# A change to a kernel

A Trainium2 kernel in Tile. Each change is traced through the code before it is run; then its result is given, and at the end why.

## The inputs

From the reference program:

~~~python
D_MODEL = 2048
BATCH = 1
SEQ = 512
DEPTH = 1
CTX_LEN = 256
GRID_W = 64
D_MIX = D_MODEL
GLA_HEADS = 4
GLA_DK = 128
GLA_DV = 256
GLA_KW = GLA_HEADS * GLA_DK
GLA_VW = GLA_HEADS * GLA_DV
GATE_RANK = 16
GATE_NORM = 16.0
CHUNK = 64
CONV_W = D_MIX - GLA_VW
CONV_K = 3
FFN_HIDDEN = -(-8 * D_MODEL // (3 * 256)) * 256
IN_COLS = 2 * GLA_KW + 2 * GLA_VW + 2 * GATE_RANK + 3 * CONV_W
EPS = 1e-6
kernel_name = "hymba_style_gla_shortconv_flow_block"
_drawn_inputs = setup_inputs
def setup_inputs(seed: int = 0) -> dict:
    key = jax.random.key(seed)
    ks = jax.random.split(key, 24)
    nrm = lambda k, shape, s: jax.random.normal(k, shape, jnp.float32) * s
    D, L = D_MODEL, DEPTH
    return {
        "x": nrm(ks[0], (BATCH, SEQ, D), 1.0),
        "c": nrm(ks[1], (BATCH, D), 1.0),
        "ctx": nrm(ks[2], (BATCH, CTX_LEN, D), 1.0),
        "c_ctx": nrm(ks[3], (D,), 1.0),
        "w_mod": nrm(ks[4], (L, D, 6 * D), 0.5 * D ** -0.5),
        "b_mod": nrm(ks[5], (L, 6 * D), 0.01),
        "norm1_g": 1.0 + nrm(ks[6], (L, D), 0.05),
        "norm2_g": 1.0 + nrm(ks[7], (L, D), 0.05),
        "w_in": nrm(ks[8], (L, D, IN_COLS), D ** -0.5),
        "w_gate_f": nrm(ks[9], (L, GATE_RANK, GLA_KW), GATE_RANK ** -0.5),
        "b_gate_f": nrm(ks[10], (L, GLA_KW), 0.1),
        "w_gate_b": nrm(ks[11], (L, GATE_RANK, GLA_KW), GATE_RANK ** -0.5),
        "b_gate_b": nrm(ks[12], (L, GLA_KW), 0.1),
        "gla_norm_g": 1.0 + nrm(ks[13], (L, GLA_DV), 0.05),
        "conv_w": nrm(ks[14], (L, CONV_K, CONV_W), CONV_K ** -0.5),
        "w_out": nrm(ks[15], (L, D_MIX, D), D_MIX ** -0.5),
        "w_ffn_gate": nrm(ks[16], (L, D, FFN_HIDDEN), D ** -0.5),
        "w_ffn_up": nrm(ks[17], (L, D, FFN_HIDDEN), D ** -0.5),
        "w_ffn_down": nrm(ks[18], (L, FFN_HIDDEN, D), FFN_HIDDEN ** -0.5),
        "final_g": 1.0 + nrm(ks[19], (D,), 0.05),
    }
def setup_inputs(seed=0):
    import zlib
    import numpy as np
    out = dict(_drawn_inputs(seed))
    spreads = {}
    factors = {'ctx': 3.25,
     'c_ctx': 4.959,
     'b_mod': 3.826,
     'norm2_g': 3.762,
     'w_gate_f': 3.641,
     'b_gate_f': 8.0,
     'w_gate_b': 3.18,
     'b_gate_b': 8.0,
     'gla_norm_g': 7.403}
    for name, (base, spread) in spreads.items():
        noise = np.random.default_rng([zlib.crc32(name.encode()), seed]).standard_normal(out[name].shape)
        drawn = base * np.exp(spread * noise) if base else spread * noise
        out[name] = __import__('jax').numpy.asarray(drawn.astype(out[name].dtype))
    for name, factor in factors.items():
        out[name] = (out[name] * factor).astype(out[name].dtype)
    return out
~~~

## The kernel

This version passes the check below. Parts that the changes do not touch are left out, as marked.

~~~python
from contextlib import ExitStack
import concourse.bass as bass
import concourse.tile as tile
from concourse import mybir
from concourse._compat import with_exitstack
F32 = mybir.dt.float32
F32R = mybir.dt.float32r
U8 = mybir.dt.uint8
AF = mybir.ActivationFunctionType
ALU = mybir.AluOpType
P = 128
D = 2048
KD = D // P
SEQ = 512
CTX = 256
NX = SEQ // P
NCT = CTX // P
HEADS = 4
DK = 128
DV = 256
CHUNK = 64
GRID_W = 64
CONV_T = 8
FFN = 5632
HT = FFN // P
HALF = SEQ // 2
NB = 512
NBD = D // NB
NPU = FFN // NB
GROUPS = (8, 8, 6)
MIX1, MIX2 = (8, 9, 10, 11, 0, 1, 2, 3), (12, 13, 4, 5, 14, 15, 6, 7)
EPS = 1e-6
GATE_NORM = 16.0
QSCALE = DK ** -0.5
C_G1, C_G2, C_BMOD, C_GLA, C_CONV = 0, 16, 32, 128, 130
NCOLS = 154
B_ID, B_ONE = range(2)
B_TRIF, B_TRIB, B_SUFF, B_SUFB, B_MF, B_MB, B_ONE16, B_SELX, B_SELC = range(9)
NID, NBLK = 2, 9
S_SEL, S_QUAD = 0, 2
NSM = 34
# ... lines 42 to 48 left out
):
    nc = tc.nc
    ALL = slice(None)
    cpool = ctx.enter_context(tc.tile_pool(name="cpool", bufs=1))
    wpool = ctx.enter_context(tc.tile_pool(name="wpool", bufs=1))
    xpool = ctx.enter_context(tc.tile_pool(name="xpool", bufs=24))
    es_ps = ExitStack()
    pspool = es_ps.enter_context(tc.tile_pool(name="pspool", bufs=1, space=bass.MemoryType.PSUM))
    es_ep = ExitStack()
    epool = es_ep.enter_context(tc.tile_pool(name="epool", bufs=1, side="right"))
    def big(dtype=F32):
        return xpool.tile([P, SEQ], dtype, tag="t", name="big")
    def hbig(dtype=F32, name="hbig"):
        return xpool.tile([P, SEQ], dtype, tag="h", name=name, bufs=32)
    def bank(name="bank"):
        return pspool.tile([P, 512], F32, tag="g", name=name, bufs=5)
    def abank(name="abank"):
        return pspool.tile([P, 512], F32, tag="a", name=name, bufs=3)
    def banks6():
        return [abank("acc6") for _ in range(3)] + [bank("acc6") for _ in range(3)]
    def mm(o, l, r, start, stop):
        nc.tensor.matmul(o, l, r, start=start, stop=stop, skip_group_check=True)
    def mm3(o, l, r, start, stop):
        mm(o, l[1], r[0], start, False)
        mm(o, l[0], r[1], False, False)
        mm(o, l[0], r[0], False, stop)
    def sl(pair, *idx):
        return pair[0][idx], pair[1][idx]
    def split(hi, lo, src, eng=None):
        nc.scalar.copy(hi, src)
        (eng or nc.vector).tensor_tensor(lo, src, hi, op=ALU.subtract)
    def split_scaled(hi, lo, src, scale):
        nc.scalar.activation(hi, src, AF.Copy, scale=scale)
        nc.vector.scalar_tensor_tensor(lo, src, scale, hi.bitcast(F32), op0=ALU.mult, op1=ALU.subtract)
    def split_shifted(hi, lo, src, shift):
        nc.scalar.activation(hi, src, AF.Identity, bias=shift)
        nc.vector.scalar_tensor_tensor(lo, src, shift, hi.bitcast(F32), op0=ALU.add, op1=ALU.subtract)
    def load_raw(src):
        n = src.shape[-1]
        r = wpool.tile([P, 1024], F32, tag="raw", name="raw", bufs=4)
        nc.sync.dma_start(r[:, :n], src)
        return r[:, :n]
    def load_w(src, k, eng=None):
        r = load_raw(src)
        n = r.shape[-1]
        hi = wpool.tile([P, 1024], F32R, tag="whi", name="whi", bufs=3)
        lo = wpool.tile([P, 1024], F32R, tag="wlo", name="wlo", bufs=3)
        split(hi[:, :n], lo[:, :n], r, eng)
        return (hi[:, :n].rearrange("p (k n) -> p k n", k=k),
                lo[:, :n].rearrange("p (k n) -> p k n", k=k))
    def tok(t, tt):
        return t[:, tt * P : tt * P + P]
    def col(i):
        return colt[:, i : i + 1]
    def rsqrt_of_sum(pool, s, scale, n):
        ms = pool.tile([P, n], F32, tag="rs_m", name="rs_m", bufs=2)
        t = pool.tile([P, n], F32, tag="rs_t", name="rs_t", bufs=2)
        r = pool.tile([P, n], F32, tag="rs_r", name="rs_r", bufs=2)
        nc.vector.tensor_scalar(ms, s, scale, EPS, op0=ALU.mult, op1=ALU.add)
        nc.scalar.activation(t, ms, AF.Sqrt)
        nc.vector.reciprocal(r, t)
        nc.vector.tensor_tensor(t, r, r, op=ALU.mult)
        nc.vector.tensor_tensor(t, t, ms, op=ALU.mult)
        nc.vector.tensor_scalar(t, t, -0.5, 1.5, op0=ALU.mult, op1=ALU.add)
        nc.vector.tensor_tensor(r, r, t, op=ALU.mult)
        return r
    def row_bcast(ps, pool, r):
        for tt in range(r.shape[-1]):
            dg = pool.tile([P, P], F32, tag="rb_d", name="rb_d", bufs=2)
            nc.vector.tensor_scalar(dg, ident, r[:, tt : tt + 1], None, op0=ALU.mult)
            mm(tok(ps, tt), ones, dg, tt == 0, True)
    cidt = cpool.tile([P, NID, P], F32, name="cidt")
    smt = cpool.tile([P, NSM], F32, name="smt")
    colt = cpool.tile([P, NCOLS], F32, name="colt")
    modacc = cpool.tile([P, 64, 2], F32, name="modacc")
    modv = cpool.tile([P, 64], F32, name="modv")
    gsc2 = cpool.tile([P, KD], F32, name="gsc2")
    cbc = epool.tile([P, D], F32, name="cbc")
    cstt = epool.tile([P, NBLK, P], F32, name="cstt")
    gatet = epool.tile([33, 2, 512], F32, name="gatet")
    lfT = epool.tile([33, SEQ + CTX], F32, name="lfT")
    maskt = epool.tile([P, 2, SEQ], U8, name="maskt")
# ... lines 131 to 134 left out
    hcpool = es_hc.enter_context(tc.tile_pool(name="hcpool", bufs=1, side="right"))
    ccolt = hcpool.tile([P, KD, 2], F32, name="ccolt")
    silsh = hcpool.tile([P, 2, KD, 32], F32, tag="lg", name="silsh")
    sil, shs = silsh[:, 0], silsh[:, 1]
    bsc1 = hcpool.tile([P, KD], F32, name="bsc1")
# ... lines 140 to 144 left out
    def mod_cols(src, c0, n):
# ... lines 146 to 160 left out
        tm = hcpool.tile([P, 512], F32, tag="tm", name="tm", bufs=1)
# ... lines 162 to 169 left out
    def scaled_chunk(i):
        if i in sc_at:
            pcs = mod_cols(wsc, i, sc_at[i])
            for c in range(sc_at[i]):
                gx = hcpool.tile([P, 2], F32, tag="gx", name="gx", bufs=4)
# ... lines 175 to 182 left out
        for n, src, acc, dst, q in ((SEQ, xt, saccx, hx, 0), (CTX, ct, saccc, hc, 1)):
            if q == 0:
                if i % 2:
                    both = wpool.tile([P, 2, n], F32R, tag="ch", name="hhl", bufs=8)
# ... lines 187 to 196 left out
            else:
                sq = hcpool.tile([P, n], F32, tag=f"sq{q}", name="sq", bufs=2)
# ... lines 199 to 203 left out
    for i in range(KD):
        if i % 2 == 0:
            wkp = load_w(wk[i // 2], 2) if i else wk0[0]
        if i + 1 < KD:
            scaled_chunk(i + 1)
# ... lines 209 to 215 left out
    for d in range(2):
        for tt in range(NX):
            nc.gpsimd.tensor_copy(maskt[:, d, tt * P : tt * P + P], cstt[:, B_MF + d, :])
    kT, kc = [], []
    for h in range(HEADS):
        kT.append(big())
        (nc.scalar.copy if h % 2 else nc.vector.tensor_copy)(kT[h], acck[h])
    for tt in range(NCT):
        kc.append(big())
        (nc.scalar.copy if tt % 2 else nc.vector.tensor_copy)(kc[tt], accc[tt])
    pss = bank("pss")
    for tt in range(NX):
        mm(pss[:, tt : tt + 1], tok(saccx, tt), onecol, tt == 0, True)
    for tt in range(NCT):
        mm(pss[:, NX + tt : NX + tt + 1], tok(saccc, tt), onecol, False, True)
    r6 = rsqrt_of_sum(hcpool, pss[:, : NX + NCT], 1.0 / D, NX + NCT)
    rbx, rbc = big(), big()[:, :CTX]
# ... lines 233 to 241 left out
    def shift_chunk(i):
        for n, h, rb, q in ((SEQ, hx[i], rbx, 0), (CTX, hc[i], rbc, 1)):
            t = hcpool.tile([P, n], F32, tag=f"sq{q}", name="ht", bufs=2)
            nc.gpsimd.tensor_tensor(t, h[0].bitcast(F32), h[1].bitcast(F32), op=ALU.add)
            nc.vector.tensor_tensor(t, t, rb, op=ALU.mult)
            sh = shs[:, i, q : q + 1]
            if q == 0:
                nc.vector.tensor_scalar(t, t, sh, None, op0=ALU.add)
                split(h[0], h[1], t)
                hraw[i] = t
            else:
                split_shifted(h[0], h[1], t, sh)
    def stat(i, tt):
        if tt < NX:
            return sl(hx[i], ALL, slice(tt * P, tt * P + P))
        return sl(hc[i], ALL, slice((tt - NX) * P, (tt - NX) * P + P))
    def lf_part(pl, i):
        j = 32 * (i % 4)
        mm(pl[j : j + 32, :], wl3[:, i, :], hraw[i], i < 4, i >= 12)
    def lf_finish(pl, a, n):
        t = hcpool.tile([P, SEQ], F32, tag="lfs", name="lfs", bufs=1)
        nc.scalar.copy(t[:, :n], pl[:, :n])
        ps = bank("ps")
        mm(ps[:32, :n], smt[:, S_QUAD : S_QUAD + 32], t[:, :n], True, True)
        nc.scalar.copy(lfT[:32, a : a + n], ps[:32, :n])
    nc.sync.dma_start(wlt, wl.rearrange("p k n -> p (k n)"))
# ... lines 268 to 284 left out
    for tt in range(NX):
        for hh in range(2):
            if tt % 2 == 0:
                vx[hh][tt // 2] = xpool.tile([P, 2, DV], F32, tag="t", name="vx")
            nc.scalar.activation(vx[hh][tt // 2][:, tt % 2, :], accv[tt][:, hh * DV : hh * DV + DV], AF.Copy,
                                 scale=r6[:, tt : tt + 1])
    for tt in range(NCT):
        vc[tt][0] = big()
        nc.vector.tensor_scalar(vc[tt][0], accv[NX + tt], r6[:, NX + tt : NX + tt + 1], None, op0=ALU.mult)
    for h in range(HEADS):
        nc.vector.tensor_tensor(kT[h], kT[h], rbx, op=ALU.mult)
    nc.sync.dma_start(cbc, crow.partition_broadcast(P))
    nc.scalar.activation(cbc, cbc, AF.Silu)
    nmod, owed = [0], [0.0]
    def mod_some(n, last):
        owed[0] += n
        while owed[0] >= 1 and nmod[0] < last:
            j = nmod[0]
            for hf in range(2):
                w = load_raw(wm2[j][:, hf * 1024 : hf * 1024 + 1024])
                nc.vector.tensor_tensor_reduce(
                    out=w, in0=w, in1=cbc[:, hf * 1024 : hf * 1024 + 1024], scale=1.0, scalar=0.0,
                    op0=ALU.mult, op1=ALU.add, accum_out=modacc[:, j, hf : hf + 1])
            nmod[0] += 1
            owed[0] -= 1
    MOD_STEP = 0.95
    def mod_finish(a, b):
        nc.vector.tensor_tensor(modv[:, a:b], modacc[:, a:b, 0], modacc[:, a:b, 1], op=ALU.add)
        nc.vector.tensor_tensor(modv[:, a:b], modv[:, a:b], colt[:, C_BMOD + 32 + a : C_BMOD + 32 + b], op=ALU.add)
    def shares(i):
        if i == 0:
            sh_t["pl"] = bank("pl")
        pl, j = sh_t["pl"], 32 * (i % 4)
        for part in range(2):
            mm(pl[j : j + 32, :CTX], wl3[:, i, :], hc[i][part].bitcast(F32), i < 4 and part == 0, i >= 12 and part == 1)
        if i % 8 == 0:
            sh_t["pb"] = bank("pb")
        pb = sh_t["pb"]
        w = load_raw((wk if i < 8 else wv[0])[i % 8]).rearrange("p (k n) -> p k n", k=2)
        for kk in range(2):
            k = 2 * (i % 8) + kk
            jj = 32 * (k % 4)
            mm(pb[jj : jj + 32, :], shs[:, k, :], w[:, kk, :], k < 4, k >= 12)
        if i % 8 == 7:
            t = hcpool.tile([P, SEQ], F32, tag="lfs", name="bs", bufs=1)
            nc.scalar.copy(t, pb)
            pbc = bank("pbc")
            mm(pbc, cstt[:, B_SELC, :], t, True, True)
            if i < 8:
                for tt in range(NCT):
# ... lines 335 to 337 left out
                for h in range(HEADS):
                    mm(pbk[:, 2 * h : 2 * h + 2], tok(t, h), selt, h == 0, True)
                bk = hcpool.tile([P, 8], F32, name="bk")
                nc.vector.tensor_copy(bk, pbk[:, :8])
                for h in range(HEADS):
                    nc.vector.tensor_scalar(kT[h], kT[h], bk[:, 2 * h : 2 * h + 1], None, op0=ALU.add)
            else:
                for tt in range(NCT):
                    nc.vector.tensor_tensor(vc[tt][0], vc[tt][0], pbc, op=ALU.add)
                pbx = bank("pbx")
                mm(pbx, cstt[:, B_SELX, :], t, True, True)
                for hh in range(2):
                    for t2 in range(2):
# ... lines 351 to 355 left out
    for i in range(KD):
# ... lines 357 to 364 left out
        elif i == 5:
            lf_finish(pl, 0, SEQ)
        else:
            for k in ((2 * i - 12, 2 * i - 11) if i < 12 else (i,)):
                shares(k)
    for tt in range(NX):
        for hh in range(2):
            if tt % 2 == 0:
                vx[2 + hh][tt // 2] = xpool.tile([P, 2, DV], F32, tag="t", name="vx")
# ... lines 374 to 378 left out
    def log_gates(pool, tag, pzs, las):
        t = pool.tile([P, 2, 512], F32, tag=tag, name="lg")
        for i in range(2):
            nc.scalar.activation(t[:, i, :], pzs[i], AF.Abs)
        nc.scalar.activation(t, t, AF.Exp, scale=-1.0)
        nc.scalar.activation(t, t, AF.Ln, bias=onecol)
        for i in range(2):
            nc.vector.scalar_tensor_tensor(las[i], pzs[i], 0.0, t[:, i, :], op0=ALU.min, op1=ALU.subtract)
    def proj_units(acc, wsrc, x, units=(0, 1), part=ALL):
        for n, u in enumerate(units):
            w = load_w(wsrc[u], 8)
            for k in range(8):
                mm3(acc[:, part], sl(w, ALL, k), sl(x[8 * u + k], ALL, part), n == 0 and k == 0, n == 1 and k == 7)
            yield
    S0 = []
    q_t = {}
    def do_q(h):
        acc = abank("acc")
        yield from proj_units(acc, wq[h], hx)
        q_t[h] = big()
        nc.scalar.activation(q_t[h], acc, AF.Copy, scale=QSCALE)
    def do_ctx():
        las, kds = [], [[], []]
        for d in range(2):
            pzs = [bank("pzs") for _ in range(NCT)]
            for tt in range(NCT):
                mm(pzs[tt], lfT[:, SEQ + tt * P : SEQ + tt * P + P], gatet[:, d, :], True, True)
            las.append([big() for _ in range(NCT)])
            log_gates(hcpool, "lg", pzs, las[d])
            yield
        for d in range(2):
            for tt in range(NCT):
                pz = bank("pz")
                whole = tt == d
                mm(pz, cstt[:, B_SUFF + d, :], las[d][tt], True, not whole)
                if whole:
                    mm(pz, one16, las[d][1 - tt], False, True)
                tag, bufs = (("sq0", 2), (("lfs", "tm")[tt], 1))[d]
                e = hcpool.tile([P, 512], F32, tag=tag, name="kdc", bufs=bufs)
                nc.scalar.activation(e, pz, AF.Exp)
                nc.vector.tensor_tensor(e, e, kc[tt], op=ALU.mult)
                kds[d].append(e)
            yield
        S0[:] = [xpool.tile([P, 2, DV], F32, tag="t", name="s0") for h in range(HEADS)]
        for d in range(2):
            for hp in range(2):
# ... lines 425 to 430 left out
                for hh in range(2):
                    nc.any.tensor_copy(S0[2 * hp + hh][:, d, :], pz[:, hh * DV : hh * DV + DV])
            yield
    mix = [None] * 16
    def do_g(h):
        for vh in range(2):
            acc = abank("acc")
            yield from proj_units(acc, wg[2 * h + vh], hx)
            t = big()
            nc.scalar.activation(t, acc, AF.Silu)
            mix[2 * h + vh] = t
    def weave(stages, fill):
        for _ in stages:
            next(fill, None)
            mod_some(MOD_STEP, 64)
        for _ in fill:
            mod_some(MOD_STEP, 64)
    weave(do_ctx(), (None for g in (do_q(0), do_q(1)) for _ in g))
    es_hc.close()
    es_g = ExitStack()
    gp = es_g.enter_context(tc.tile_pool(name="gp", bufs=1, side="right"))
    msk = []
    for d in range(2):
        t = hbig()
        nc.gpsimd.memset(t, 0.0)
        msk.append(t)
    las = [[hbig() for tt in range(NX)] for d in range(2)]
    def do_gates():
        for tt in range(NX):
            pzs = [bank("pzs") for _ in range(2)]
            for d in range(2):
                mm(pzs[d], tok(lfT, tt), gatet[:, d, :], True, True)
            log_gates(gp, "on", pzs, [las[0][tt], las[1][tt]])
            yield
    def do_gla(h):
        pk = bank("pk")
# ... lines 467 to 470 left out
        qe, kd, dec, kes = [], [], [], []
        blocks = lambda t, i: t.rearrange("p (b t) -> p b t", t=P)[:, :, i]
        for d in range(2):
            mid, far = ((P // 2 - 1, P - 1), (P // 2, 0))[d]
            pcm = bank("pcm")
            for tt in range(NX):
                mm(tok(pcm, tt), tok(las[d][tt], h), cstt[:, B_TRIF + d, :], tt == 0, True)
            e = hbig(name="qe")
            nc.scalar.activation(e, pcm, AF.Exp)
            ke = hbig(name="ke")
            nc.scalar.activation(ke, pcm, AF.Exp, scale=-1.0)
            dc = gp.tile([P, 2, NX], F32, tag=f"dec{d}", name="dc")
            nc.vector.tensor_copy(dc[:, 0, :], blocks(e, mid))
            nc.vector.tensor_tensor(dc[:, 1, :], blocks(e, mid), blocks(e, far), op=ALU.mult)
            nc.vector.tensor_tensor(e, e, q_t[h], op=ALU.mult)
            nc.vector.tensor_copy(blocks(e, mid), blocks(q_t[h], mid))
            nc.vector.tensor_tensor(ke, ke, kT[h], op=ALU.mult)
            nc.vector.tensor_copy(blocks(ke, mid), blocks(kT[h], mid))
            psf = bank("psf")
            for tt in range(NX):
                mm(tok(psf, tt), cstt[:, B_SUFF + d, :], tok(las[d][tt], h), tt == 0, True)
            kk = hbig(name="kk")
            nc.scalar.activation(kk, psf, AF.Exp)
            nc.vector.tensor_tensor(kk, kk, kn, op=ALU.mult)
            qe.append(e)
            kd.append(kk)
            dec.append(dc)
            kes.append(ke)
            yield
        for d in range(2):
            psc = bank("psc")
            for tt in range(NX):
                mm(tok(psc, tt), tok(kes[d], tt), tok(qe[d], tt), tt == 0, True)
            nc.vector.copy_predicated(msk[d], maskt[:, d, :], psc)
        sc = big()
        nc.vector.tensor_tensor(sc, msk[0], msk[1], op=ALU.add)
        po = [bank("po") for _ in range(2)]
        vpart = lambda tt: vx[h][tt // 2][:, tt % 2, :]
        opart = lambda tt: po[tt // 2][:, (tt % 2) * DV : (tt % 2) * DV + DV]
        S = [S0[h][:, 0, :], S0[h][:, 1, :]]
        for step in range(NX):
            tts = (step, NX - 1 - step)
            smid = []
            for d in range(2):
                t = gp.tile([P, DV], F32, tag=f"sm{d}", name="sm", bufs=2)
                nc.scalar.activation(t, S[d], AF.Copy, scale=dec[d][:, 0, tts[d] : tts[d] + 1])
                smid.append(t)
            if step < NX - 1:
                pd = bank("pd")
                for d in range(2):
                    mm(pd[:, d * DV : d * DV + DV], tok(kd[d], tts[d]), vpart(tts[d]), d == 0, True)
                for d in range(2):
                    sn = gp.tile([P, DV], F32, tag=f"s{d}", name="sn", bufs=2)
                    nc.vector.scalar_tensor_tensor(sn, S[d], dec[d][:, 1, tts[d] : tts[d] + 1],
                                                   pd[:, d * DV : d * DV + DV], op0=ALU.mult, op1=ALU.add)
                    S[d] = sn
            for d in range(2):
                mm(opart(tts[d]), tok(qe[d], tts[d]), smid[d], step == 0, False)
            yield
        for tt in range(NX):
            mm(opart(tt), tok(sc, tt), vpart(tt), False, tt % 2 == 1)
        on = gp.tile([P, NX, DV], F32, tag="on", name="on")
        ss = gp.tile([P, NX], F32, tag="ss", name="ss")
        for tt in range(NX):
            nc.scalar.activation(on[:, tt, :], opart(tt), AF.Square, accum_out=ss[:, tt : tt + 1])
        r = rsqrt_of_sum(gp, ss, 1.0 / DV, NX)
        for tt in range(NX):
            nc.scalar.activation(on[:, tt, :], opart(tt), AF.Copy, scale=r[:, tt : tt + 1])
        yield
        for vh in range(2):
            pt = bank("pt")
            for tt in range(NX):
                nc.tensor.transpose(tok(pt, tt), on[:, tt, vh * P : vh * P + P], ident)
            m = mix[2 * h + vh]
            nc.vector.scalar_tensor_tensor(m, pt, col(C_GLA + vh), m, op0=ALU.mult, op1=ALU.mult)
    def do_conv(c):
        acc = abank("acc")
        yield from proj_units(acc, wc[2, c], hx)
        xs = big()
        nc.scalar.copy(xs, acc)
        acc = abank("acc")
        yield from proj_units(acc, wc[1, c], hx)
        nc.vector.tensor_tensor(xs, xs, acc, op=ALU.mult)
        y = big()
        w = [col(C_CONV + j * CONV_T + c) for j in range(3)]
        nc.vector.tensor_scalar(y, xs, w[1], None, op0=ALU.mult)
        y3 = y.rearrange("p (r t) -> p r t", t=GRID_W)
        u3 = xs.rearrange("p (r t) -> p r t", t=GRID_W)
        nc.vector.scalar_tensor_tensor(y3[:, :, 1:], u3[:, :, :-1], w[0], y3[:, :, 1:], op0=ALU.mult, op1=ALU.add)
        nc.vector.scalar_tensor_tensor(y3[:, :, :-1], u3[:, :, 1:], w[2], y3[:, :, :-1], op0=ALU.mult, op1=ALU.add)
        acc = abank("acc")
        yield from proj_units(acc, wc[0, c], hx)
        nc.vector.tensor_tensor(y, y, acc, op=ALU.mult)
        mix[8 + c] = y
# ... lines 565 to 578 left out
    fpool = ctx.enter_context(tc.tile_pool(name="fpool", bufs=1, side="right", reuse_waits="tile"))
    es_ps.close()
    ps2 = ctx.enter_context(tc.tile_pool(name="ps2", bufs=8, space=bass.MemoryType.PSUM, reuse_waits="tile"))
    ctx.enter_context(tc.manual_schedule(engines={mybir.EngineType.SP}))
    A11, S1, S2, S4, S3, A12, A22 = range(7)
    def bank8(name="bank8"):
        return ps2.tile([P, 512], F32, tag="b", name=name)
    def row2k(name):
        return fpool.tile([P, NB], F32, tag="e", name=name, bufs=17)
    def new_a(nk):
        return [[None] * (nk // 2) for _ in range(7)]
    def a_unit(A, i, u, spill=()):
        if A[i][u] is None:
            A[i][u] = tuple(fpool.tile([P, 2, HALF], F32R, tag="e", name=f"a{i}{p}", bufs=17) if (i, u) in spill else
                            xpool.tile([P, 2, HALF], F32R, tag="h" if i < 4 else "t", name=f"a{i}{p}",
                                       bufs=32 if i < 4 else 24) for p in "hl")
        return A[i][u]
    def prep_a(A, pieces, order, spill=()):
        tmp = {}
        tt = nc.vector.tensor_tensor
        def put(u, sel, i, src):
            hi, lo = a_unit(A, i, u, spill)
            split(hi[:, sel, :], lo[:, sel, :], src)
        def one(i, u, sel, a11, a12, a21, a22):
            if i == S1:
                if u not in tmp:
                    tmp[u] = row2k("s").rearrange("p (k t) -> p k t", k=2)
                tt(tmp[u][:, sel, :], a21(), a22(), op=ALU.add)
            elif i == S2:
                tt(tmp[u][:, sel, :], tmp[u][:, sel, :], a11(), op=ALU.subtract)
            elif i == S4:
                tt(tmp[u][:, sel, :], a12(), tmp[u][:, sel, :], op=ALU.subtract)
            if i == S3:
                t = row2k("s3").rearrange("p (k t) -> p k t", k=2)[:, sel, :]
                tt(t, a11(), a21(), op=ALU.subtract)
                put(u, sel, i, t)
            elif i in (S1, S2, S4):
                put(u, sel, i, tmp[u][:, sel, :])
            else:
                put(u, sel, i, {A11: a11, A12: a12, A22: a22}[i]())
        for group in order:
            for piece in pieces:
                for i in group if type(group) is tuple else (group,):
                    one(i, *piece)
            yield
    ALL_STEPS = ("1", "5", "63", "7", "24")
    def seven(A, wsrc, nk, after, steps=ALL_STEPS, before={}):
        nu = nk // 2
        tt = nc.vector.tensor_tensor
        X, Y, Z, a, b = [], [], [], [None] * nu, [None] * nu
        def held(bl, u):
            r = wpool.tile([P, 2 * NB], F32, tag="ch", name="ch", bufs=8)
            nc.sync.dma_start(r, wsrc(bl, u))
            return r
        def product(i, u, r, acc, first):
            hi = wpool.tile([P, 1024], F32R, tag="whi", name="whi", bufs=3)
            lo = wpool.tile([P, 1024], F32R, tag="wlo", name="wlo", bufs=3)
            split(hi, lo, r)
            if first and u == 0:
                acc += [bank8("acc"), bank8("acc")]
            for t in range(2):
                for k in range(2):
                    mm3(acc[t], sl(A[i][u], ALL, k, slice(t * P, t * P + P)),
                        (hi[:, k * NB : k * NB + NB], lo[:, k * NB : k * NB + NB]),
                        first and u == 0 and k == 0, u == nu - 1 and k == 1)
        for step in steps:
            if step in before:
                before[step]()
            for u in range(nu):
                end = u == nu - 1
                if step == "1":
                    a[u] = held(0, u)
                    product(A11, u, a[u], X, True)
                    if end:
                        after["u1"](X)
                elif step == "5":
                    b[u] = held(1, u)
                    tt(a[u], b[u], a[u], op=ALU.subtract)
                    product(S1, u, a[u], Y, True)
                    if end:
                        after["v"](Y)
                elif step == "63":
                    d = load_raw(wsrc(3, u))
                    tt(a[u], d, a[u], op=ALU.subtract)
                    product(S2, u, a[u], X, False)
                    if end:
                        after["u2"](X)
                    product(S4, u, d, Y, False)
                    tt(b[u], d, b[u], op=ALU.subtract)
                    if end:
                        after["c12"](Y)
                elif step == "7":
                    product(S3, u, b[u], X, False)
                    if end:
                        after["u3"](X)
                else:
                    c = load_raw(wsrc(2, u))
                    if "2" in step:
                        product(A12, u, c, Z, True)
                        if end:
                            after["c11"](Z)
                    if "4" in step:
                        tt(a[u], c, a[u], op=ALU.subtract)
                        product(A22, u, a[u], X, False)
                        if end:
                            after["c21"](X)
    def sums(take, roomy=False):
        s = {}
        def copied(name):
            def f(acc):
                s[name] = [big() if roomy and name == "v" else row2k(name) for _ in range(2)]
                for t in range(2):
                    nc.scalar.copy(s[name][t], acc[t])
            return f
        def added(name, tt0, c):
            def f(acc):
                for t in range(2):
                    nc.vector.tensor_tensor(s[name][t], s[name][t], acc[t], op=ALU.add)
                    take(tt0 + t, c, s[name][t], None)
            return f
        def direct(acc):
            for t in range(2):
                take(2 + t, 0, None, acc[t])
        return {"u1": copied("u1"), "v": copied("v"), "u2": copied("u2"), "c12": added("u2", 0, 1),
                "u3": added("v", 2, 1), "c11": added("u1", 0, 0), "c21": direct}
    def cols_to_row(a, name):
        pt = bank8("ptr")
        nc.tensor.transpose(pt[:KD, :P], modv[:, a : a + KD], ident)
        t = row2k(name)[:KD, :P]
        nc.scalar.copy(t, pt[:KD, :P])
        row = tc.dram_tile([1, D], F32, name=name + "d")
        nc.scalar.dma_start(row.rearrange("a (k p) -> (a k) p", p=P), t)
        return row
    def bcast(row, d, tile):
        nc.sync.dma_start(tile, row[0, d * NB : d * NB + NB].partition_broadcast(P))
        return tile
    gt1d, gt2d = cols_to_row(0, "gt1"), cols_to_row(48, "gt2")
    A = new_a(16 // 2)
    mx = lambda i, hf: (lambda: mix[i][:, hf * HALF : hf * HALF + HALF])
    for _ in prep_a(A, [(n // 2, n % 2, mx(k, 0), mx(l, 0), mx(k, 1), mx(l, 1)) for n, (k, l) in enumerate(zip(MIX1, MIX2))],
                    (A11, S1, S2, S4, S3, (A12, A22)), spill=((A22, 2), (A22, 3))):
        pass
    xn = [[None] * NBD for _ in range(NX)]
    ssq = fpool.tile([P, NX, NBD], F32, name="ssq")
    xnd = tc.dram_tile([NX, P, D], F32, name="xnd")
    def row_scale(ss, tt0, n):
        s = fpool.tile([P, n], F32, tag="ss", name="ss", bufs=2)
        nc.vector.tensor_reduce(s, ss[:, tt0 : tt0 + n, :], axis=mybir.AxisListType.X, op=ALU.add)
        return rsqrt_of_sum(fpool, s, 1.0 / D, n)
    raws, xs = {}, {}
    def norm2_scale(hf):
        r = row_scale(ssq, 2 * hf, 2)
        for d in range(NBD):
            for t in range(2):
                xs[2 * hf + t, d] = big() if hf else hbig()
                nc.scalar.activation(xs[2 * hf + t, d], xn[2 * hf + t][d], AF.Copy, scale=r[:, t : t + 1])
    def norm2_back(hf):
        for u in range(8):
            pt = bank8("pt")
            dst = row2k("h2") if hf else hbig()
            dst = dst.rearrange("p (k t) -> p k t", k=2)
            for kk in range(2):
                k = 2 * u + kk
                for t in range(2):
                    nc.tensor.transpose(pt[:, (2 * kk + t) * P : (2 * kk + t) * P + P],
                                        xs[2 * hf + t, k // 4][:, k % 4 * P : k % 4 * P + P], ident)
            for kk in range(2):
                k = 2 * u + kk
                src = pt[:, kk * HALF : kk * HALF + HALF]
                nc.scalar.activation(dst[:, kk, :], src, AF.Identity, scale=gsc2[:, k : k + 1],
                                     bias=modv[:, 16 + k : 17 + k])
            raws[hf, u] = dst
    A2 = new_a(8)
    rw = lambda hf, u: (lambda: raws[hf, u])
    gen = prep_a(A2, [(u, ALL, rw(0, u), rw(0, 4 + u), rw(1, u), rw(1, 4 + u)) for u in range(4)],
                 (A11, A12, S1, S2, S3, S4, A22))
    def half_a():
        norm2_scale(0)
        norm2_back(0)
        next(gen)
        next(gen)
    for p in range(NBD // 2):
        gb = [None, None]
        def load_x(p=p, gb=gb):
            for c in range(2):
                gb[c] = bcast(gt1d, 2 * p + c, big())
                for tt in range(NX):
                    xn[tt][2 * p + c] = row2k("xn") if p == 0 else hbig()
                    nc.sync.dma_start(xn[tt][2 * p + c], xr[tt, :, (2 * p + c) * NB : (2 * p + c) * NB + NB])
        def take(tt, c, t, acc):
            d = 2 * p + c
            if t is None:
                t = row2k("g21")
                nc.vector.tensor_tensor(t, acc, gb[c], op=ALU.mult)
            else:
                nc.vector.tensor_tensor(t, t, gb[c], op=ALU.mult)
            nc.vector.tensor_tensor(xn[tt][d], xn[tt][d], t, op=ALU.add)
            nc.scalar.activation(t, xn[tt][d], AF.Square, accum_out=ssq[:, tt, d : d + 1])
            nc.gpsimd.dma_start(xnd[tt, :, d * NB : d * NB + NB], xn[tt][d])
        before = {"63": load_x}
        if p:
            before["7"] = half_a
        seven(A, lambda b, u: wo[p, b, u], 8, sums(take, True), ("1", "5", "63", "2", "7", "4") if p else ALL_STEPS, before)
    norm2_scale(1)
    A = A2
    opd = [tc.dram_tile([7, 2, P, 2, HALF], F32, name=f"opd{j}") for j in range(NPU)]
    acts = {}
    def half_b():
        norm2_back(1)
        for _ in gen:
            pass
    back_state = {}
    def back(j):
        pts = {}
        for n, (kh, hf) in enumerate(((0, 0), (1, 1), (0, 1), (1, 0))):
            pts[hf, kh] = pt = bank8("pt")
            for i in range(2):
                for t in range(2):
                    q = 2 * i + kh
                    nc.tensor.transpose(pt[:, (2 * i + t) * P : (2 * i + t) * P + P],
                                        acts[j][2 * hf + t][:, q * P : q * P + P], ident)
        back_state[j] = pts
    def back_part(j, part):
        pts = back_state[j]
        tt = nc.vector.tensor_tensor
        def put(i, src):
            hi, lo = (fpool.tile([P, SEQ], F32R, tag="e", name=f"o{p}", bufs=17) for p in "hl")
            split(hi, lo, src)
            nc.scalar.dma_start(opd[j][i, 0].rearrange("p k t -> p (k t)"), hi.bitcast(F32))
            nc.gpsimd.dma_start(opd[j][i, 1].rearrange("p k t -> p (k t)"), lo.bitcast(F32))
        if part == 0:
            put(A11, pts[0, 0])
            put(A22, pts[1, 1])
            s, s3 = pts["s"] = row2k("s"), row2k("s3")
            nc.scalar.copy(s, pts[1, 1])
            tt(s, s, pts[1, 0], op=ALU.add)
            put(S1, s)
            nc.scalar.copy(s3, pts[0, 0])
        else:
            s, s3 = pts["s"]
            tt(s, s, s3, op=ALU.subtract)
            put(S2, s)
            tt(s3, s3, pts[1, 0], op=ALU.subtract)
            put(S3, s3)
            put(A12, pts[0, 1])
            tt(s, pts[0, 1], s, op=ALU.subtract)
            put(S4, s)
    for j in range(NPU):
        got = acts[j] = [None] * NX
        ups = {}
        def take(tt, c, t, acc):
            if c == 1:
                ups[tt] = t
            elif t is None:
                got[tt] = row2k("g21")
                nc.scalar.activation(got[tt], acc, AF.Silu)
            else:
                got[tt] = t
                nc.scalar.activation(t, t, AF.Silu)
            if tt in ups and got[tt] is not None:
                nc.vector.tensor_tensor(got[tt], got[tt], ups[tt], op=ALU.mult)
        if j == 0:
            steps, before = ("1", "2", "5", "63", "7", "4"), {"5": half_b}
        else:
            steps = ALL_STEPS
            before = {"5": lambda: back(j - 1), "63": lambda: back_part(j - 1, 0), "7": lambda: back_part(j - 1, 1)}
        seven(A, lambda b, u: wu[j, b, u], 8, sums(take), steps, before)
    y = [[row2k("y") for _ in range(NBD)] for _ in range(NX)]
    ssf = fpool.tile([P, NX, NBD], F32, name="ssf")
    u0 = w0 = 0
    nus = [nk // 2 for nk in GROUPS]
    Ad = [new_a(nk) for nk in GROUPS]
    def load_ops(g, *ops):
        if g == len(GROUPS):
            return
        for i in ops:
            for u in range(nus[g]):
                for n, part in enumerate(a_unit(Ad[g], i, u)):
                    nc.sync.dma_start(part.bitcast(F32), opd[sum(nus[:g]) + u][i, n])
    load_ops(0, A11, S1)
    for g, nk in enumerate(GROUPS):
        A, nu = Ad[g], nus[g]
        last = g == len(GROUPS) - 1
# ... lines 862 to 864 left out
        for p in range(NBD // 2):
            fast = last and p == 1
            def before_63():
                if p == 0 and g == 0:
                    back_part(NPU - 1, 0)
                if p == 0:
                    load_ops(g, A12, A22)
                else:
                    load_ops(g + 1, A11)
            def before_5():
                if p == 0:
                    load_ops(g, S2, S4, S3) if g == 0 else load_ops(g, S3)
                if p == 0 and g == 0:
                    back(NPU - 1)
            before = {"5": before_5, "63": before_63}
            if p == 0 and g == 0:
                before["7"] = lambda: back_part(NPU - 1, 1)
            if p and not last:
                before["7"] = lambda: load_ops(g + 1, S1)
                before["24"] = lambda: load_ops(g + 1, S2, S4)
            def upd(tt0, c, new):
                def f(acc):
                    for t in range(2):
                        o = y[tt0 + t][2 * p + c]
                        if g == 0 and new:
                            nc.scalar.copy(o, acc[t])
                        else:
                            nc.vector.tensor_tensor(o, o, acc[t], op=ALU.add)
                        if last and not new:
                            finish_block(tt0 + t, 2 * p + c)
                    if fast and c == 0 and not new:
                        finish_rows(tt0)
                return f
            def finish_block(tt, d):
                o = y[tt][d]
                x = big()
                nc.sync.dma_start(x, xnd[tt, :, d * NB : d * NB + NB])
                nc.vector.tensor_tensor(o, o, gt2b[d], op=ALU.mult)
                nc.vector.tensor_tensor(o, o, x, op=ALU.add)
                nc.scalar.activation(x, o, AF.Square, accum_out=ssf[:, tt, d : d + 1])
            def finish_rows(tt0):
                r = row_scale(ssf, tt0, 2)
                for t in range(2):
                    for d in range(NBD):
                        o = y[tt0 + t][d]
                        nc.vector.scalar_tensor_tensor(o, o, r[:, t : t + 1], fgb[d], op0=ALU.mult, op1=ALU.mult)
                        nc.gpsimd.dma_start(out[tt0 + t, :, d * NB : d * NB + NB], o)
            seven(A, lambda b, u: wd[w0 + b * nu + u], nk, {
                "u1": upd(0, 0, True), "v": upd(2, 1, True), "u2": upd(0, 1, True), "c12": upd(0, 1, False),
                "u3": upd(2, 1, False), "c11": upd(0, 0, False), "c21": upd(2, 0, g == 0)},
                ("1", "5", "63", "2", "7", "4") if fast else ALL_STEPS, before)
            w0 += 4 * nu
def _constants(np):
# ... lines 918 to 941 left out
def _layout(np, inputs):
    f = lambda n: np.asarray(inputs[n], dtype=np.float32)
    def ktiles(w):
        n = w.shape[1] // P
        return w.reshape(2, 8, P, n, P).transpose(3, 0, 2, 1, 4).reshape(n, 2, P, 1024)
    def kpairs(w):
        return w.reshape(8, 2, P, 512).transpose(0, 2, 1, 3).reshape(8, P, 1024)
    def blocks(w, k1, k2, cols):
        c1, w2, c2 = cols
        cut = lambda m, k, c: m.reshape(-1, P, m.shape[1])[k][:, :, c * NB : c * NB + NB]
        return np.stack([cut(m, k, c).reshape(-1, 2, P, NB).transpose(0, 2, 1, 3).reshape(-1, P, 2 * NB)
                         for k in (k1, k2) for m, c in ((w, c1), (w2, c2))])
    def colmaj(v):
        return v.reshape(-1, P).T
# ... lines 956 to 967 left out
    wo, wfg, wfu, wfd = f("w_out")[0], f("w_ffn_gate")[0], f("w_ffn_up")[0], f("w_ffn_down")[0]
    k1, k2 = list(MIX1), list(MIX2)
    halves = list(range(8)), list(range(8, 16))
    wd, h0 = [], 0
# ... lines 972 to 989 left out
        "wl": w_in[:, 3072:3104].reshape(KD, P, 32).transpose(1, 0, 2),
        "wq": ktiles(w_in[:, 0:512]),
        "wg": ktiles(w_in[:, 2048:3072]),
        "wc": np.stack([ktiles(conv[:, j * 1024 : j * 1024 + 1024]) for j in range(3)]),
        "wo": np.stack([blocks(wo, k1, k2, (2 * p, wo, 2 * p + 1)) for p in range(NBD // 2)]),
        "wu": np.stack([blocks(wfg, halves[0], halves[1], (j, wfu, j)) for j in range(NPU)]),
        "wd": wd,
    }
def kernel(**inputs):
    import numpy as np
    import concourse.bacc as bacc
    from concourse.bass_utils import run_bass_kernel_spmd
    nc = bacc.Bacc("TRN2", target_bir_lowering=False, num_devices=1, dynamic_dma_scratch_size=1024)
    arrays, args = {}, []
    for name, a in _layout(np, inputs).items():
        arrays[name] = np.ascontiguousarray(a)
        args.append(nc.dram_tensor(name, a.shape, mybir.dt.from_np(a.dtype), kind="ExternalInput").ap())
    args.append(nc.dram_tensor("out", (NX, P, D), F32, kind="ExternalOutput").ap())
    with tile.TileContext(nc) as tc:
        tile_hybrid_block(tc, *args)
    r = run_bass_kernel_spmd(nc, [arrays], core_ids=[0])
    return np.ascontiguousarray(r.results[0]["out"]).reshape(1, SEQ, D)
~~~

## The check

Each version is built for the chip and then run in the instruction-level simulator with its race detector on. The run must end, and the outputs must be finite and agree with the reference within bounds. A version can fail by a data race, a semaphore race, a deadlock, NaN or inf, wrong values, a read of memory that it has not written, or a refusal by the build. The simulator fills memory that was never written with NaN and refuses most reads of bytes that still belong to an earlier tile. Tile gives a tile its slot at its first write; tiles of one tag take their slots in the order in which the code first writes them, while other ready work may be reordered; a deadlock over slots is found when the kernel is built.

## Change 1, to the kernel above

~~~diff
--- before.py
+++ after.py
@@ -307,7 +307,7 @@
                     op0=ALU.mult, op1=ALU.add, accum_out=modacc[:, j, hf : hf + 1])
             nmod[0] += 1
             owed[0] -= 1
-    MOD_STEP = 0.95
+    MOD_STEP = 0.85
     def mod_finish(a, b):
         nc.vector.tensor_tensor(modv[:, a:b], modacc[:, a:b, 0], modacc[:, a:b, 1], op=ALU.add)
         nc.vector.tensor_tensor(modv[:, a:b], modv[:, a:b], colt[:, C_BMOD + 32 + a : C_BMOD + 32 + b], op=ALU.add)
@@ -497,6 +497,7 @@
             dec.append(dc)
             kes.append(ke)
             yield
+        yield
         for d in range(2):
             psc = bank("psc")
             for tt in range(NX):
@@ -533,9 +534,11 @@
         ss = gp.tile([P, NX], F32, tag="ss", name="ss")
         for tt in range(NX):
             nc.scalar.activation(on[:, tt, :], opart(tt), AF.Square, accum_out=ss[:, tt : tt + 1])
+        yield
         r = rsqrt_of_sum(gp, ss, 1.0 / DV, NX)
         for tt in range(NX):
             nc.scalar.activation(on[:, tt, :], opart(tt), AF.Copy, scale=r[:, tt : tt + 1])
+        yield
         yield
         for vh in range(2):
             pt = bank("pt")
@@ -715,9 +718,9 @@
     gt1d, gt2d = cols_to_row(0, "gt1"), cols_to_row(48, "gt2")
     A = new_a(16 // 2)
     mx = lambda i, hf: (lambda: mix[i][:, hf * HALF : hf * HALF + HALF])
-    for _ in prep_a(A, [(n // 2, n % 2, mx(k, 0), mx(l, 0), mx(k, 1), mx(l, 1)) for n, (k, l) in enumerate(zip(MIX1, MIX2))],
-                    (A11, S1, S2, S4, S3, (A12, A22)), spill=((A22, 2), (A22, 3))):
-        pass
+    gen1 = prep_a(A, [(n // 2, n % 2, mx(k, 0), mx(l, 0), mx(k, 1), mx(l, 1)) for n, (k, l) in enumerate(zip(MIX1, MIX2))],
+                  (A11, S1, (S2, S4), S3, (A12, A22)), spill=((A22, 2), (A22, 3)))
+    next(gen1)
     xn = [[None] * NBD for _ in range(NX)]
     ssq = fpool.tile([P, NX, NBD], F32, name="ssq")
     xnd = tc.dram_tile([NX, P, D], F32, name="xnd")
@@ -731,7 +734,11 @@
         for d in range(NBD):
             for t in range(2):
                 xs[2 * hf + t, d] = big() if hf else hbig()
-                nc.scalar.activation(xs[2 * hf + t, d], xn[2 * hf + t][d], AF.Copy, scale=r[:, t : t + 1])
+                src, rt = xn[2 * hf + t][d], r[:, t : t + 1]
+                if t:
+                    nc.gpsimd.tensor_scalar(xs[2 * hf + t, d], src, rt, None, op0=ALU.mult)
+                else:
+                    nc.scalar.activation(xs[2 * hf + t, d], src, AF.Copy, scale=rt)
     def norm2_back(hf):
         for u in range(8):
             pt = bank8("pt")
@@ -751,7 +758,7 @@
     A2 = new_a(8)
     rw = lambda hf, u: (lambda: raws[hf, u])
     gen = prep_a(A2, [(u, ALL, rw(0, u), rw(0, 4 + u), rw(1, u), rw(1, 4 + u)) for u in range(4)],
-                 (A11, A12, S1, S2, S3, S4, A22))
+                 (A11, A12, S1, (S2, S4), S3, A22))
     def half_a():
         norm2_scale(0)
         norm2_back(0)
@@ -775,9 +782,11 @@
             nc.vector.tensor_tensor(xn[tt][d], xn[tt][d], t, op=ALU.add)
             nc.scalar.activation(t, xn[tt][d], AF.Square, accum_out=ssq[:, tt, d : d + 1])
             nc.gpsimd.dma_start(xnd[tt, :, d * NB : d * NB + NB], xn[tt][d])
-        before = {"63": load_x}
-        if p:
-            before["7"] = half_a
+        if p == 0:
+            before = {"5": lambda: next(gen1), "63": lambda: (next(gen1), load_x()), "7": lambda: next(gen1),
+                      "24": lambda: next(gen1)}
+        else:
+            before = {"63": load_x, "7": half_a}
         seven(A, lambda b, u: wo[p, b, u], 8, sums(take, True), ("1", "5", "63", "2", "7", "4") if p else ALL_STEPS, before)
     norm2_scale(1)
     A = A2
@@ -785,8 +794,7 @@
     acts = {}
     def half_b():
         norm2_back(1)
-        for _ in gen:
-            pass
+        next(gen)
     back_state = {}
     def back(j):
         pts = {}
@@ -838,7 +846,8 @@
             if tt in ups and got[tt] is not None:
                 nc.vector.tensor_tensor(got[tt], got[tt], ups[tt], op=ALU.mult)
         if j == 0:
-            steps, before = ("1", "2", "5", "63", "7", "4"), {"5": half_b}
+            steps = ("1", "2", "5", "63", "7", "4")
+            before = {"5": half_b, "63": lambda: next(gen), "7": lambda: next(gen), "4": lambda: next(gen)}
         else:
             steps = ALL_STEPS
             before = {"5": lambda: back(j - 1), "63": lambda: back_part(j - 1, 0), "7": lambda: back_part(j - 1, 1)}
~~~

### Trace

1. The diff in order.
 - `MOD_STEP` goes from 0.95 to 0.85 (pacing of `modacc` writes).
 - `do_gla` gets three more bare `yield`s. They touch no buffer and change only the weave.
 - The first `prep_a` becomes `gen1` with order `(A11, S1, (S2, S4), S3, (A12, A22))`, and only its first group runs at once. Tags "h" (32), "t" (24), "e" (17).
 - `norm2_scale` sends the `t == 1` product to `nc.gpsimd.tensor_scalar`.
 - `gen` becomes `(A11, A12, S1, (S2, S4), S3, A22)`.
 - The `before` dictionaries call `next(gen1)` at p = 0 and `next(gen)` at j = 0. `half_b` runs one group instead of all the remaining ones.

2. Pacing. `while owed[0] >= 1 and nmod[0] < last` produces fewer columns per yield. The lines that build the main weave and call `mod_finish` are left out, so whether all 64 columns are reached there cannot be counted on the page. The new `yield` before `rsqrt_of_sum(gp, ss, ...)` keeps `po` banks and `on` across one more fill step. The fill printed as `do_conv` and `do_g` uses `abank` (tag "a"), not tag "g", so those accumulators do not compete for the banks.

3. Do the generators have enough groups, and does each come before its reader? `gen1` has five groups: one immediate `next`, then "5", "63", "7", "24". At p = 0 the steps are `("1", "5", "63", "7", "24")`, so A11, S1, S2 with S4, S3, and A12 with A22 are each traced before their `product`. `gen` has six: two in `half_a`, S1 in `half_b` at "5", then "63", "7", "4". Step "2" reads A12, done in `half_a`. No StopIteration occurs and no operand is missing.

4. Is the merged group arithmetically the same? For each piece, S2 does `tmp = tmp - a11` and is split, then S4 does `tmp = a12 - tmp`. That gives S4 = a12 - S2, as before. In the pieces of the first product `sel` is n % 2, so the two halves of `tmp[u]` are handled separately and each is complete before use. The values hold.

5. The GPSIMD product: output `hbig()` or `big()`, input `xn`, scalar `r[:, t : t + 1]` from `fpool`, all in SBUF. The Trainium skill bars GPSIMD from PSUM, and none of these is there. `r` is written by the last `tensor_tensor` of `rsqrt_of_sum`, and Tile orders that dependency.

6. Slots of `gen1`, tag "e" at p = 0: u1 takes 2, `tmp` 4, then `xn` 8, making 14 even before `tmp` is freed; u2 makes 16 at most. `s3` tiles are temporary. Spilled A22 units add 4 after u2 is released: u1 2 + xn 8 + 4 = 14, and g21 brings 16 of 17. Tag "h" holds exactly 4 operands × 4 units × 2 = 32.

7. Tag "t" for `gen1`. Now v (2, `big` because roomy) and `gb` (2) precede S3. Mix 16 + 4 = 20. Each S3 unit adds 2 and its two pieces release two `mix[k]`, since S3 is the last reader of a11 and a21. The total stays at 20 with a peak of 22. v and `gb[1]` go after "u3", leaving 17. A12 and A22 of unit 0 bring 21, its pieces free two `mix[l]` for 19, unit 1 peaks at 23, and units 2 and 3 add only A12 (A22 is spilled), 23 each. It fits, with one slot to spare.

8. Slots of `gen`, tag "h". `A2 = new_a(8)` has 4 units, each hi and lo taking one slot; `"h" if i < 4` covers A11, S1, S2, S4. All are read by every `seven(A, ...)` up to j = 10, so they stay. `raws[0, u]`, eight tiles, are also `hbig()`. Who reads them last? `raws[0, 0..3]` is a11: A11, S2, S3. `raws[0, 4..7]` is a12: A12, S4.
 In the old order S3 came before S4. At S4: A11 8 + S1 8 + S2 8 + four raws = 28; each unit frees one and takes two, ending 29, 30, 31, 32. It fits exactly.

9. The same count with the new order, where S3 follows (S2, S4). Start: A11 8 + S1 8 + raws 8 = 24, with xn and xs of the earlier part taken as already free, the best case.
 - u = 0: S2 gives 26; S4's subtraction frees raws[0,4], 25; its pair gives 27.
 - u = 1: S2 gives 29; raws[0,5] freed, 28; S4 gives 30.
 - u = 2: S2 gives 32; raws[0,6] freed, 31; S4's hi gives 32; S4's lo needs a 33rd slot.

10. Can anything free an "h" slot at that moment? Holders: A11 8, S1 8, S2 6, S4 5, raws[0,0..3] and raws[0,7].
 - raws[0,7] is freed by S4 of unit 3, which overwrites `tmp[3]` in place. That must wait for `put` of S2 unit 3 to read `tmp[3]`, and that `put` first writes "h" tiles that come after the blocked lo.
 - raws[0,0..3] wait for S3's `tt(t, a11(), a21(), ...)`. S3 is traced at "7", but it does not depend on S4. Could the scheduler bring it forward? Its output `t` is `row2k("s3")`, tag "e".
 - Tiles of one tag are first written in code order. Between S4 and S3 the code traces `after["u2"](X)` in step "63", where `copied("u2")` allocates two `row2k`. Those copies need X complete through `product(S2, 3, ...)`, hence S2 unit 3, hence "h" slots after the blocked one.
 So s3 waits for u2, u2 for S2 unit 3, that for S4 unit 2's lo, and the lo for raws[0,0..3], which only s3's instruction releases. The cycle is closed.

11. Could A11 or S1 release sooner? Step "1" of j = 1 reads `A[A11]`, and that `seven` comes after j = 0. No. `gen1` avoids this trap because its a11 and a12 are `mix` tiles of tag "t", not "h".

12. Weighing: the groups, values and engine legality hold, and the first product fits its slots. Whether the slower `mod_some` still reaches 64 stays open behind left-out lines, but would show only in a run. The slot cycle in the second `prep_a` does not depend on timing and is met while the kernel is built. The forecast is a deadlock over the "h" slots, at the lo tile of S4 unit 2.

Verdict before the run: it deadlocks (chance of passing: 5 in 100).

### Result

The version deadlocked.

~~~text
DeadlockException: Deadlock detected!
Tile a3l_7750 (needed by I-7752, InstTensorTensor from kernel.py::79) is waiting for a slot of tag 'h' of pool 'xpool' (bufs=32); all of that tag's slots are held by a0h_7166, a0h_7170, a0h_7174, a0h_7178, a0l_7167, a0l_7171, a0l_7175, a0l_7179, a1h_7619, a1h_7625, a1h_7631, a1h_7637, a1l_7620, a1l_7626, a1l_7632, a1l_7638, a2h_7724, a2h_7734, a2h_7744, a2l_7725, a2l_7735, a2l_7745, a3h_7729, a3h_7739, a3h_7749, a3l_7730, a3l_7740, hbig_7103, hbig_7111, hbig_7119, hbig_7127, hbig_7159.
Tile ch_8103 (needed by I-8104, InstDMACopy from kernel.py::634) is waiting for a slot of tag 'ch' (without tag= or offset=, a tile's tag is its name) of pool 'wpool' (bufs=8); all of that tag's slots are held by ch_7397, ch_7417, ch_7435, ch_7453, ch_7641, ch_7662, ch_7681, ch_7700.
Tile whi_7939 (needed by I-7941, InstTensorCopy from kernel.py::78) is waiting for a slot of tag 'whi' (without tag= or offset=, a tile's tag is its name) of pool 'wpool' (bufs=3); all of that tag's slots are held by whi_7854, whi_7874, whi_7894.
If the tiles on a line above must be live at the same time, raise bufs= for their tag or give some of them another tag.
  line 1017, in kernel: with tile.TileContext(nc) as tc:
~~~

## Trying a fix

Steps 8 to 10 found it: `a3l_7750` is the lo of S4 unit 2, refused with tag 'h' full at 32; `hbig_7103`, `hbig_7111`, `hbig_7119`, `hbig_7127` are the raws awaiting S3. S3 must run before S2 and S4 in their group, ahead of `u2`.

~~~diff
--- before.py
+++ after.py
@@ -759,5 +759,5 @@
     rw = lambda hf, u: (lambda: raws[hf, u])
     gen = prep_a(A2, [(u, ALL, rw(0, u), rw(0, 4 + u), rw(1, u), rw(1, 4 + u)) for u in range(4)],
-                 (A11, A12, S1, (S2, S4), S3, A22))
+                 (A11, A12, S1, (S3, S2, S4), A22))
     def half_a():
         norm2_scale(0)
@@ -848,5 +848,5 @@
         if j == 0:
             steps = ("1", "2", "5", "63", "7", "4")
-            before = {"5": half_b, "63": lambda: next(gen), "7": lambda: next(gen), "4": lambda: next(gen)}
+            before = {"5": half_b, "63": lambda: next(gen), "4": lambda: next(gen)}
         else:
             steps = ALL_STEPS
~~~

From 24 "h" slots, each unit frees two raws and takes four, ending 26, 28, 30, 32. Five groups meet five `next` calls. Tag "e" is tight: two `got`, eight h2, four `tmp`, two `v` and one s3 make 17; then each S3 frees `raws[1, u]`. Tag "t" ends at 24. The hidden risk is `MOD_STEP` 0.85, whose reach to 64 columns likely rests on left-out lines. Chance of passing: 77 in 100.

The patched version passed the check.

The check passes: with S3 first in its group the slots suffice, and 64 columns and the Pool product hold at the check's values; the patched version was not run on a chip. The patch cures the fault for the check, giving up S3's separate turn at "7". "S3 must run before S2 and S4" is too strong: by the count, S2, S3, S4 also fits. No run tested either hunk alone. `gen1` needs no mending.

## Why change 1 failed

The rule is the stated one: a tile takes its slot at its first write, and tiles of one tag are first written in code order. When a tag is full, at least one of the tiles that hold its slots must therefore have a last use that does not itself wait behind the blocked write. Before the change, `half_b` drained `gen` at "5", with S3 ahead of S4 and no product's copy traced between the groups it drained.

On a chip. The build stops while the instructions are being ordered, so no program exists and nothing reaches a chip.

The trace in hindsight. The forecast was right, and steps 8 to 10 decided it: the count and the tile were those of the message. The link in step 10 through tag "e" follows from the first-write rule; the message does not print it, but the patched version, which traces S3 ahead of u2, is consistent with it. Step 2 rested on left-out lines; the patched version passes with 0.85, so that pacing is no fault here. The slot fits of `gen1` in steps 6 and 7 are borne out: the patched version leaves `gen1` as changed and passes. The Pool product in step 5 holds as well, since the values now agree.

To carry over. When the groups of an operand-preparing generator are reordered or spread over later steps, recount the tag's slots unit by unit, and check, where the tag is full, whether at least one held tile has a last reader that does not wait, for data or for a slot of any tag, behind the blocked write.
